# A change to a kernel

A Trainium2 kernel in Tile for eight cores. Each change is traced through the code before it is run; then its result is given, and at the end why.

## The inputs

From the reference program:

~~~python
D_MODEL = 1024
BATCH = 1
SEQ = 512
DEPTH = 1
RET_HEADS = 4
RET_DK = 128
RET_DV = D_MODEL // RET_HEADS
GDN_HEADS = 4
GDN_DK = 128
GDN_DV = D_MODEL // GDN_HEADS
CHUNK = 64
CONV_K = 4
N_GROUPS = 4
EXPERTS_PER_GROUP = 4
TOP_K = 2
D_FF_EXPERT = 512
ROPE_BASE = 10000.0
NORM_EPS = 1e-6
L2_EPS = 1e-6
N_MOD = 6
RET_QK = RET_HEADS * RET_DK
RET_V = RET_HEADS * RET_DV
GDN_QK = GDN_HEADS * GDN_DK
GDN_V = GDN_HEADS * GDN_DV
IN_WIDTHS = (RET_QK, RET_QK, RET_V, RET_V, GDN_QK, GDN_QK, GDN_V, GDN_V, GDN_HEADS, GDN_HEADS, D_MODEL, D_MODEL)
D_IN = sum(IN_WIDTHS)
F32 = jnp.float32
kernel_name = 'hybrid_retention_gdn_hmoe_block'
_drawn_inputs = setup_float32
def setup_float32(seed: int = 0) -> dict:
    key = jax.random.key(0)
    ks = jax.random.split(key, 20)
    L, G, E, F = DEPTH, N_GROUPS, EXPERTS_PER_GROUP, D_FF_EXPERT
    def nrm(k, shape, scale):
        return jax.random.normal(k, shape, F32) * scale
    dt = jnp.exp(jax.random.uniform(ks[8], (L, GDN_HEADS), F32, math.log(1e-3), math.log(1e-1)))
    return {
        'x': nrm(ks[0], (BATCH, SEQ, D_MODEL), 1.0),
        'c': nrm(ks[1], (BATCH, D_MODEL), 1.0),
        'mod_w': nrm(ks[2], (L, D_MODEL, N_MOD * D_MODEL), 0.5 * D_MODEL ** -0.5),
        'mod_b': nrm(ks[3], (L, N_MOD * D_MODEL), 0.02),
        'norm_mix_w': 1.0 + nrm(ks[4], (L, D_MODEL), 0.02),
        'w_in': nrm(ks[5], (L, D_MODEL, D_IN), D_MODEL ** -0.5),
        'gdn_conv_w': nrm(ks[6], (L, CONV_K, 2 * GDN_QK + GDN_V), CONV_K ** -0.5),
        'gdn_a_log': jnp.log(jax.random.uniform(ks[7], (L, GDN_HEADS), F32, 1.0, 16.0)),
        'gdn_dt_bias': dt + jnp.log(-jnp.expm1(-dt)),
        'gdn_norm_w': 1.0 + nrm(ks[9], (L, GDN_DV), 0.02),
        'w_out': nrm(ks[10], (L, D_MODEL, D_MODEL), D_MODEL ** -0.5),
        'norm_ffn_w': 1.0 + nrm(ks[11], (L, D_MODEL), 0.02),
        'w_group': nrm(ks[12], (L, D_MODEL, G), D_MODEL ** -0.5),
        'b_group': nrm(ks[13], (L, G), 0.01),
        'w_router': nrm(ks[14], (L, D_MODEL, G * E), D_MODEL ** -0.5),
        'b_router': nrm(ks[15], (L, G, E), 0.01),
        'w_gate': nrm(ks[16], (L, G, E, D_MODEL, F), D_MODEL ** -0.5),
        'w_up': nrm(ks[17], (L, G, E, D_MODEL, F), D_MODEL ** -0.5),
        'w_down': nrm(ks[18], (L, G, E, F, D_MODEL), F ** -0.5),
        'norm_out_w': 1.0 + nrm(ks[19], (D_MODEL,), 0.02),
    }
def setup_float32(seed=0):
    import zlib
    import numpy as np
    out = dict(_drawn_inputs(seed))
    spreads = {}
    factors = {'mod_b': 2.874,
     'norm_mix_w': 6.74,
     'gdn_norm_w': 8.0,
     'norm_ffn_w': 5.133,
     'b_group': 8.0,
     'b_router': 56.727,
     'norm_out_w': 7.823}
    for name, (base, spread) in spreads.items():
        noise = np.random.default_rng([zlib.crc32(name.encode()), seed]).standard_normal(out[name].shape)
        drawn = base * np.exp(spread * noise) if base else spread * noise
        out[name] = jnp.asarray(drawn.astype(out[name].dtype))
    for name, factor in factors.items():
        out[name] = (out[name] * factor).astype(out[name].dtype)
    return out
def setup_inputs():
    return {k: jnp.asarray(v).astype(jnp.bfloat16) for k, v in setup_float32(0).items()}
~~~

## The kernel

This version passes the check below. Parts that the changes do not touch are left out, as marked.

~~~python
import ml_dtypes
import numpy as np
import concourse.tile as tile
from concourse import mybir, bass
from concourse.kernels.custom_comms.mesh import (
    tile_mesh_allgather_device,
    tile_mesh_alltoall_device,
)
BF = mybir.dt.bfloat16
F32 = mybir.dt.float32
F16 = mybir.dt.float16
AF = mybir.ActivationFunctionType
ALU = mybir.AluOpType
AX = mybir.AxisListType
G8 = [list(range(8))]
T, D, DT = 512, 1024, 8
EPS = 1e-6
RS = 2.0 ** -6
NEG = -1e30
LN10 = float(np.log(1024.0))
OFF = dict(rq=0, rk=512, rv=1024, rg=2048, gq=3072, gk=3584, gv=4096, gz=5120, ga=6144, gb=6148, gta=6152, gtb=7176)
def input_shard_spec():
    c = ("core_a", "core_b", "hbm")
    return {
        "c": (None, c),
        "mod_w": (None, c, None),
        "w_gate": (None, None, None, None, None),
    }
def _tables():
    k = np.arange(128)
    perm = np.zeros((128, 128))
    perm[(k + 64) % 128, k] = 1.0
    i, j = k[None, :], k[:, None]
    bd = ((i // 16) == (j // 16)).astype(np.float64)
    half = 64
    invf = (1.0 / (np.float32(10000.0) ** (np.arange(half, dtype=np.float32) / np.float32(half)))).astype(np.float32)
    ang = (np.arange(T, dtype=np.float32)[:, None] * invf[None, :]).astype(np.float32).astype(np.float64)
    cos = np.tile(np.cos(ang).T, (2, 1))
    sin = np.concatenate([-np.sin(ang).T, np.sin(ang).T], 0)
    x = np.arange(T)[None, :]
    dm = []
    for h in range(4):
# ... lines 43 to 45 left out
    t["f16"] = np.concatenate([np.eye(128), perm, bd, 1.0 - bd, np.tile(1.0 + k[None, :], (128, 1))], 1).astype(np.float16)
    t["rope"] = np.concatenate([cos, sin], 1).astype(np.float16)
    t["bf"] = np.concatenate([np.eye(128), np.where(i > j, 0.0, NEG), np.where(i >= j, 0.0, NEG)], 1).astype(ml_dtypes.bfloat16)
    tp = np.concatenate([3 * np.arange(16) + b for b in range(3)] + [48 + np.arange(16)])
    pm = np.zeros((128, 64))
    pm[tp, np.arange(64)] = 1.0
    t["bf"] = np.concatenate([t["bf"], pm.astype(ml_dtypes.bfloat16)], 1)
    t["f32"] = np.concatenate([np.eye(128), (j <= i), ((i // 2) == (j // 2))], 1).astype(np.float32)
    t["dm"] = np.concatenate(dm, 0).astype(np.float16)
    t["oh"] = np.eye(4).astype(np.float32)
    return t
def kernel(tc, ins, outs):
    nc = tc.nc
    SP = nc.sync
    tabs = {n: nc.inline_tensor(a, name="tab_" + n) for n, a in _tables().items()}
    cm = tc.tile_pool(name="const", bufs=1)
    cp = cm.__enter__()
    ent = [cm]
    def pool(name, bufs=1, space=None):
        kw = {} if space is None else dict(space=space)
        m = tc.tile_pool(name=name, bufs=bufs, **kw)
        p = m.__enter__()
        ent.append(m)
        return p
    p1m = tc.tile_pool(name="ph1", bufs=1)
    p1 = p1m.__enter__()
    p0m = tc.tile_pool(name="ph0", bufs=1)
    p0 = p0m.__enter__()
    pw_ = [p1]
    cur = [cp]
    def tl(shape, dt, name):
        return cur[0].tile(shape, dt, name=name)
    PP = pool("psp", 2, bass.MemoryType.PSUM)
    PG = pool("psg", 4, bass.MemoryType.PSUM)
    PS = pool("pss", 2, bass.MemoryType.PSUM)
    def mm(out, lhsT, rhs, start=True, stop=True):
        return nc.tensor.matmul(out, lhsT, rhs, start=start, stop=stop)
    def pp():
        return PP.tile([128, 512], F32, name="pp")
    def pg():
        return PG.tile([128, 512], F32, name="pg")
    def psm():
        return PS.tile([128, 512], F32, name="pss")
    ET = mybir.EngineType
    def warm(n, w=512):
        p = psm()
        for i in range(n):
            mm(p[:, 0:w], wz[:, 0:128], wz[:].unsqueeze(1).to_broadcast([128, w // 128, 128]))
    order = tc.manual_schedule(engines={ET.Activation, ET.SP, ET.PE, ET.DVE})
    order.__enter__()
    nc.scalar.preload_act_table_set("natural_log_exp_and_others")
    wz = tl([128, 128], BF, "wz")
    nc.vector.memset(wz[:], 0.0)
    xs = p0.tile([128, 4, D], BF, name="xs")
    for i in range(4):
        nc.scalar.dma_start(out=xs[:, i, :], in_=ins["x"][0, i * 128:(i + 1) * 128, :])
    ccol = tl([128, 1], BF, "ccol")
    SP.dma_start(out=ccol[:], in_=ins["c"][:, :].rearrange("o p -> p o"))
    c16 = tl([128, 640], F16, "c16")
    nc.gpsimd.dma_start(out=c16[:, 0:128], in_=tabs["f16"][:, 0:128])
    id16, perm, bd1, nbd1, iota = (c16[:, q * 128:(q + 1) * 128] for q in range(5))
    mw = p1.tile([128, 6144], BF, name="mw")
    SP.dma_start(out=mw[:, 0:2048], in_=ins["mod_w"][0, :, 0:2048])
    pid = SP.partition_id()
    hid = SP.snap(pid // 2)
    jid = SP.snap(pid % 2)
    cbf = tl([128, 448], BF, "cbf")
    SP.dma_start(out=cbf[:], in_=tabs["bf"][:, :])
    idbf, mst, mca = (cbf[:, q * 128:(q + 1) * 128] for q in range(3))
    SP.dma_start(out=c16[:, 128:640], in_=tabs["f16"][:, 128:640])
    vrow = tl([73, 128], BF, "vrow")
    SP.dma_start(out=vrow[0:48, :], in_=ins["mod_b"][0].rearrange("(r p) -> r p", p=128))
    SP.dma_start(out=vrow[48:56, :], in_=ins["norm_mix_w"][0].rearrange("(r p) -> r p", p=128))
    SP.dma_start(out=vrow[56:64, :], in_=ins["norm_ffn_w"][0].rearrange("(r p) -> r p", p=128))
    SP.dma_start(out=vrow[64:72, :], in_=ins["norm_out_w"][:].rearrange("(r p) -> r p", p=128))
    SP.dma_start(out=vrow[72:73, :], in_=ins["gdn_norm_w"][0:1, bass.ds(SP.snap(jid * 128), 128)])
    W = {}
    def wload(n, perv):
        t = pw_[0].tile([128, DT, 128], BF, name="w_" + n)
        off = (pid * 128 + OFF[n]) if perv else (hid * 128 + OFF[n])
        SP.dma_start(out=t[:], in_=ins["w_in"][0, :, bass.ds(SP.snap(off), 128)].rearrange("(a p) c -> p a c", p=128))
        W[n] = t
    wload("gk", False)
    wab = tl([128, DT, 8], BF, "wab")
    SP.dma_start(out=wab[:], in_=ins["w_in"][0, :, 6144:6152].rearrange("(a p) c -> p a c", p=128))
    dtb = tl([128, 8], BF, "dtb")
    nc.gpsimd.memset(dtb[:], 0.0)
    nc.gpsimd.dma_start(out=dtb[:, 0:4], in_=ins["gdn_dt_bias"][0:1, :].to_broadcast([128, 4]))
    alg = tl([128, 4], BF, "alg")
    nc.gpsimd.dma_start(out=alg[:], in_=ins["gdn_a_log"][0:1, :].to_broadcast([128, 4]))
    ohh = tl([128, 4], F32, "ohh")
    SP.dma_start(out=ohh[:], in_=tabs["oh"][bass.ds(hid, 1), :].to_broadcast([128, 4]))
    cw = ins["gdn_conv_w"]
    crow = tl([12, 128], BF, "crow")
    for i, off in ((0, hid * 128), (1, hid * 128 + 512), (2, pid * 128 + 1024)):
        SP.dma_start(out=crow[4 * i:4 * i + 4, :], in_=cw[0, :, bass.ds(SP.snap(off), 128)])
    wload("gq", False)
    wload("gv", True)
    c32 = tl([128, 384], F32, "c32")
    SP.dma_start(out=c32[:], in_=tabs["f32"][:, :])
    id32, triu, pairm = (c32[:, q * 128:(q + 1) * 128] for q in range(3))
    wload("gz", True)
    wload("gtb", True)
    u01 = tl([128, 128], BF, "u01")
    nc.vector.tensor_scalar(u01[:], mst, 0.0, None, op0=ALU.is_ge)
    epst = tl([128, 1], F32, "epst")
    nc.vector.memset(epst[:], EPS)
    onesb = tl([128, 128], BF, "onesb")
    nc.gpsimd.memset(onesb[:], 1.0)
    ones32 = tl([128, 128], F32, "ones32")
    nc.gpsimd.memset(ones32[:], 1.0)
    sg8 = tl([128, 8], F32, "sg8")
    nc.gpsimd.memset(sg8[:, 0:4], 1.0)
    nc.gpsimd.memset(sg8[:, 4:8], -1.0)
    e0 = tl([128, 1], F32, "e0")
    nc.vector.tensor_scalar(e0[:], ccol[:], -80.0, None, op0=ALU.max)
    nc.scalar.activation(e0[:], e0[:], AF.Exp, scale=-1.0)
    nc.vector.tensor_scalar(e0[:], e0[:], 1.0, None, op0=ALU.add)
    nc.vector.reciprocal(e0[:], e0[:])
    sc = tl([128, 1], F16, "sc")
    nc.vector.tensor_mul(sc[:], e0[:], ccol[:])
    def modsend(lo, n, nm):
        pm = psm()
        for q in range(n):
            mm(pm[:, q:q + 1], mw[:, (lo + q) * 128:(lo + q + 1) * 128], sc[:])
        part = cp.tile([128, n], F32, name="mp" + nm)
        nc.scalar.activation(part[:], pm[:, 0:n], AF.Copy)
        allp = cp.tile([128, 8, n], F32, name="ma" + nm)
        tile_mesh_allgather_device(tc, allp[:], part[:], "R p f -> S p R f", replica_groups=G8)
        return allp
    def modrecv(allp, lo, n, nm):
        m = cp.tile([128, n], F32, name="mod" + nm)
        nc.vector.tensor_reduce(out=m[:], in_=allp[:].rearrange("p r f -> p f r"), axis=AX.X, op=ALU.add)
        nc.vector.tensor_add(m[:], m[:], vcol[:, lo:lo + n])
        return m
    cur[0] = p1
    ss = tl([128, 4], F32, "ss")
    sqj = p0.tile([128, D], BF, name="sqj")
    sqk = p0.tile([128, D], BF, name="sqk")
    xh = p0.tile([128, 4, D], F16, name="xh")
    rstd = tl([128, 4], F32, "rstd")
    ssx = tl([128, 2], F32, "ssx")
    def ssq3():
        nc.scalar.activation(sqj[:, 0:512], xs[:, 3, 0:512], AF.Square, accum_out=ssx[:, 0:1])
        nc.vector.scalar_tensor_tensor(sqk[:, 0:512], xs[:, 3, 512:1024], 1.0, xs[:, 3, 512:1024], op0=ALU.mult, op1=ALU.mult, accum_out=ssx[:, 1:2])
        nc.vector.tensor_add(ss[:, 3:4], ssx[:, 0:1], ssx[:, 1:2])
    def ssq(i):
        if i % 2 == 0:
            nc.scalar.activation(sqj[:], xs[:, i, :], AF.Square, accum_out=ss[:, i:i + 1])
        else:
            nc.vector.scalar_tensor_tensor(sqk[:], xs[:, i, :], 1.0, xs[:, i, :], op0=ALU.mult, op1=ALU.mult, accum_out=ss[:, i:i + 1])
    def xnorm(i):
        nc.scalar.activation(rstd[:, i:i + 2], ss[:, i:i + 2], AF.Ln, scale=1.0 / D, bias=epst[:])
        nc.scalar.activation(rstd[:, i:i + 2], rstd[:, i:i + 2], AF.Exp, scale=-0.5)
        for u in (i, i + 1):
            nc.vector.tensor_scalar(xh[:, u, :], xs[:, u, :], rstd[:, u:u + 1], None, op0=ALU.mult)
    warm(10)
    ssq(0)
    mra = modsend(0, 16, "a")
# ... lines 205 to 207 left out
    ssq3()
    warm(18)
    nc.scalar.activation(rstd[:, 2:4], ss[:, 2:4], AF.Ln, scale=1.0 / D, bias=epst[:])
    nc.scalar.activation(rstd[:, 2:4], rstd[:, 2:4], AF.Exp, scale=-0.5)
    m1 = cp.tile([128, 16], F32, name="moda")
    nc.vector.tensor_reduce(out=m1[:], in_=mra[:].rearrange("p r f -> p f r"), axis=AX.X, op=ALU.add)
    for u in (2, 3):
        nc.vector.tensor_scalar(xh[:, u, :], xs[:, u, :], rstd[:, u:u + 1], None, op0=ALU.mult)
    pv = psm()
    pvb = pv[:].bitcast(BF)
    nc.tensor.transpose(pvb[:, 0:73], vrow[0:73, :], idbf[0:73, 0:73])
    vcol = cp.tile([128, 73], F32, name="vcol")
    nc.scalar.activation(vcol[:], pvb[:, 0:73], AF.Copy)
    gnw = vcol[:, 72:73]
    vNO = cp.tile([128, 4, 48, 2], BF, name="vNO")
    nc.gpsimd.tensor_copy(vNO[:], vcol[:, 64:72].rearrange("p (h q) -> p q h", q=4).unsqueeze(2).to_broadcast([128, 4, 48, 2]))
    nc.vector.tensor_add(m1[:], m1[:], vcol[:, 0:16])
    amod = tl([128, 8], F32, "amod")
    nc.vector.scalar_tensor_tensor(amod[:], m1[:, 8:16], 1.0, vcol[:, 48:56], op0=ALU.add, op1=ALU.mult)
    xmT = tl([128, DT, T], F16, "xmT")
    for d2 in range(4):
# ... lines 229 to 233 left out
        for q in range(2):
            d = 2 * d2 + q
            if d % 2 == 0 or d == 7:
                nc.vector.tensor_scalar(xmT[:, d, :], pxv[:, q * 512:(q + 1) * 512], amod[:, d:d + 1], m1[:, d:d + 1], op0=ALU.mult, op1=ALU.add)
            else:
                nc.scalar.activation(xmT[:, d, :], pxv[:, q * 512:(q + 1) * 512], AF.Identity, scale=amod[:, d:d + 1], bias=m1[:, d:d + 1])
    p0m.__exit__(None, None, None)
    p3m = tc.tile_pool(name="ph3", bufs=1)
    pw_[0] = p3m.__enter__()
    cur[0] = cp
    wload("rk", False)
    wload("rq", False)
    rope = cp.tile([128, 2, 512], F16, name="rope")
    SP.dma_start(out=rope[:], in_=tabs["rope"][:, :].rearrange("p (a t) -> p a t", a=2))
    cos, sin = rope[:, 0, :], rope[:, 1, :]
    wload("rg", True)
    wload("gta", True)
    wload("rv", True)
    dmh = tl([128, T], F16, "dmh")
    SP.dma_start(out=dmh[:], in_=tabs["dm"][bass.ds(SP.snap(hid * 128), 128), :])
# ... lines 254 to 281 left out
    def mkdiag(a):
        for i in range(4):
            nc.vector.tensor_scalar(diag[:, a, i, :], id16[:], ccv[:, a * 4 + i:a * 4 + i + 1], None, op0=ALU.mult)
    def projh(n, p, hf):
        for k in range(4 * hf, 4 * hf + 4):
            mm(p[:], W[n][:, k, :], xmT[:, k, :], start=(k == 0), stop=(k == DT - 1))
    def projT(n):
        p = pp()
        projh(n, p, 0)
        projh(n, p, 1)
        return p
    raws = {}
    for n in ("gk", "gq", "gv"):
        r = tl([128, T + 4], F16, "raw" + n)
        nc.gpsimd.memset(r[:, 0:4], 0.0)
        raws[n] = r
    def conv(a, n):
        cpz = pp()
        for i in range(4):
            mm(cpz[:], diag[:, a, i, :], raws[n][:, 1 + i:1 + i + T], start=(i == 0), stop=(i == 3))
        return cpz
    p = projT("gk")
    nc.scalar.activation(raws["gk"][:, 4:], p[:], AF.Copy)
# ... lines 305 to 312 left out
    xabs = tl([128, 4, 8], F32, "xabs")
    nc.vector.scalar_tensor_tensor(xabs[:], xab[:], -1.0, xab[:], op0=ALU.mult, op1=ALU.max)
    lnl = tl([128, 4, 8], F32, "lnl")
    ea = tl([128, 4], F32, "ea")
# ... lines 317 to 321 left out
    nc.vector.tensor_mul(ea[:], ea[:], ohh[:])
    nc.vector.tensor_scalar(ea[:], ea[:], -1.0, None, op0=ALU.mult)
    nohh = tl([128, 4], F32, "nohh")
    nc.vector.tensor_scalar(nohh[:], ohh[:], -1.0, None, op0=ALU.mult)
    sp = tl([128, 4, 8], F32, "sp")
    spa = tl([128, 4, 8], F32, "spa")
    ld = tl([128, 4], F32, "ld")
    lb = tl([128, 4], F32, "lb")
    nc.vector.scalar_tensor_tensor(sp[:], xab[:], 0.0, lnl[:], op0=ALU.max, op1=ALU.add)
    nc.vector.tensor_tensor(spa[:, :, 0:4], sp[:, :, 0:4], ea[:].unsqueeze(1).to_broadcast([128, 4, 4]), op=ALU.mult)
    nc.vector.tensor_reduce(out=ld[:], in_=spa[:, :, 0:4], axis=AX.X, op=ALU.add)
    nc.vector.tensor_tensor(spa[:, :, 4:8], sp[:, :, 4:8], nohh[:].unsqueeze(1).to_broadcast([128, 4, 4]), op=ALU.mult)
    nc.vector.tensor_reduce(out=lb[:], in_=spa[:, :, 4:8], axis=AX.X, op=ALU.add)
    nc.vector.tensor_copy(raws["gq"][:, 4:], p[:])
    pgc = psm()
# ... lines 337 to 346 left out
    cK = tl([128, 4], F32, "cK")
    nc.vector.tensor_scalar(cK[:], g[:, 0:4], -1.0, None, op0=ALU.mult)
    nc.vector.tensor_sub(cols[:, 1, :], g[:, 4:8], g[:, 0:4])
    nc.vector.tensor_copy(cols[:, 2, :], lb[:])
# ... lines 351 to 358 left out
    pks = pg()
    mm(pks[:], onesb[:], ksq[:])
    nc.vector.tensor_mul(qsq[:], qT[:], qT[:])
    pRA = pg()
    for n in range(4):
        s = slice(n * 128, (n + 1) * 128)
        mm(pRA[:, s], cols[:, 0, n:n + 1].to_broadcast([128, 128]), id32[:], True, False)
        mm(pRA[:, s], idbf[:], mst[:], False, True)
    pqs = pg()
    mm(pqs[:], onesb[:], qsq[:])
    knr = tl([128, T], F16, "knr")
    knl = tl([128, T], F32, "knl")
# ... lines 371 to 383 left out
    U = tl([128, T], F16, "U")
# ... lines 385 to 389 left out
    for n in range(4):
        s = slice(n * 128, (n + 1) * 128)
        mm(pRQ2[:, s], g[:, n:n + 1].to_broadcast([128, 128]), id32[:], True, False)
        mm(pRQ2[:, s], idbf[:], mca[:], False, True)
    pt = pg()
    ptv = pt[:].bitcast(F16)
    for n in range(4):
        s = slice(n * 128, (n + 1) * 128)
        nc.tensor.transpose(ptv[:, s], U[:, s], id16[:])
    r4 = lambda t: t.rearrange("p (n t) -> p n t", n=4)
    b4 = lambda t: t.unsqueeze(1).to_broadcast([128, 4, 128])
    Ub = tl([128, T], F16, "Ub")
    nc.vector.tensor_tensor(r4(Ub[:]), r4(U[:]), b4(bd1), op=ALU.mult)
# ... lines 403 to 411 left out
    def bc4(col):
        return col.unsqueeze(2).to_broadcast([128, 4, 128])
    id4 = b4(id16)
    def prod(l, r):
        p = pg()
        for n in range(4):
            s = slice(n * 128, (n + 1) * 128)
            mm(p[:, s], l[:, s], r[:, s])
        return p
    def ev(p, name, eng):
        t = tl([128, T], F16, name)
        if eng == "a":
            nc.scalar.activation(t[:], p[:], AF.Copy)
        else:
            nc.vector.tensor_copy(t[:], p[:])
        return t
    def evadd(p, o, name):
        t = tl([128, T], F16, name)
        nc.vector.tensor_tensor(t[:], p[:], o[:], op=ALU.add)
        return t
    IU = tl([128, T], F16, "IU")
    nc.gpsimd.tensor_tensor(r4(IU[:]), r4(Ub[:]), id4, op=ALU.add)
    eI = tl([128, 4, 128], F16, "eI")
    nc.gpsimd.tensor_tensor(eI[:], id4, bc4(ecol[:, 3, :]), op=ALU.mult)
    ro = {}
    fs = {}
    def f_rope(n, hf):
        if hf == 0:
            fs[n] = pp()
        projh(n, fs[n], hf)
        if hf == 1:
            r = tl([128, T], F16, "rr")
            nc.scalar.activation(r[:], fs[n][:], AF.Copy, scale=1.0 if n == "rk" else 128.0 ** -0.5 * RS)
            fs[n + "r"] = r
    def f_rope2(n):
        r = fs[n + "r"]
        p2 = pp()
        mm(p2[:], perm[:], r[:])
        t1 = tl([128, T], F16, "t1")
        nc.vector.tensor_mul(t1[:], r[:], cos[:])
        t2 = tl([128, T], F16, "t2")
        nc.vector.tensor_tensor(t2[:], p2[:], sin[:], op=ALU.mult)
        o = tl([128, T], F16, "ro" + n)
        nc.vector.tensor_add(o[:], t1[:], t2[:])
        ro[n] = o
    rv = tl([128, 4, 128], F16, "rv")
    def f_rv(hf):
        if hf == 0:
            fs["rv"] = pp()
        pv2 = fs["rv"]
        for i in (2 * hf, 2 * hf + 1):
            for k in range(DT):
                mm(pv2[:, i * 128:(i + 1) * 128], xmT[:, k, i * 128:(i + 1) * 128], W["rv"][:, k, :], start=(k == 0), stop=(k == DT - 1))
        if hf == 1:
            nc.scalar.activation(rv[:], pv2[:].rearrange("p (n t) -> p n t", n=4), AF.Copy)
    sd = []
    def f_score(J):
        w = T - 128 * J
        ps = pp()
        mm(ps[:, 0:w], ro["rk"][:, J * 128:(J + 1) * 128], ro["rq"][:, J * 128:])
        t = tl([128, w], F16, f"sd{J}")
        nc.vector.tensor_tensor(t[:], ps[:, 0:w], dmh[:, 0:w], op=ALU.mult)
        sd.append(t)
    def f_por():
        por = psm()
        for J in range(4):
            mm(por[:, J * 128:], rv[:, J, :], sd[J][:], start=(J == 0), stop=(J == 3))
        fs["por"] = por
    def f_gate(n, nm, hf):
        if hf == 0:
            fs[n] = pp()
        projh(n, fs[n], hf)
        if hf == 1:
            z = tl([128, T], F16, "z0" if n in ("gz", "rg") else "z1")
            if n in ("gz", "rg"):
                nc.scalar.activation(z[:], fs[n][:], AF.Silu)
                fs["z" + nm] = z
            else:
                nc.scalar.activation(z[:], fs[n][:], AF.Tanh, scale=0.5)
                gg = tl([128, T], F16, "gg" + nm)
# ... lines 492 to 494 left out
    def stats(p, nm):
        pay = tl([128, 8, 96], F32, "pay" + nm)
        pays[nm] = pay
        sq = ksq if nm == "B" else qsq
        nc.scalar.activation(sq[:], p[:], AF.Square)
        pq = pg()
        mm(pq[:], onesb[:], sq[:])
        return pq
    def stats2(pq, nm):
        nc.scalar.activation(pays[nm][:, :, 32:96], pq[:].rearrange("p (s t) -> p s t", s=8), AF.Copy)
    def send(p, gg, scal, nm):
        nc.vector.scalar_tensor_tensor(pays[nm][:].bitcast(F16)[:, :, 0:64], p[:].rearrange("p (s t) -> p s t", s=8), scal, gg[:].rearrange("p (s t) -> p s t", s=8), op0=ALU.mult, op1=ALU.mult)
        rec = cp.tile([128, 8, 96], F32, name="rec" + nm)
        tile_mesh_alltoall_device(tc, rec[:], pays[nm][:], replica_groups=G8)
        return rec
    def f_set6():
        nc.scalar.preload_act_table_set("natural_log_exp_and_others")
    def f_mod():
        fs["mrb"] = modsend(16, 32, "b")
    fills = [
        lambda: f_gate("gz", "B", 0), lambda: f_gate("gz", "B", 1),
        lambda: f_gate("gtb", "B", 0), lambda: f_gate("gtb", "B", 1),
        lambda: f_rope("rk", 0), lambda: (f_rope("rk", 1), f_mod()),
        lambda: f_rope("rq", 0), lambda: (f_rope2("rk"), f_rope("rq", 1)),
        lambda: f_gate("rg", "A", 0), lambda: (f_rope2("rq"), f_gate("rg", "A", 1)),
        lambda: f_gate("gta", "A", 0), lambda: f_gate("gta", "A", 1),
        lambda: f_rv(0), lambda: f_rv(1),
        lambda: (f_score(0), f_score(1)), lambda: (f_score(2), f_score(3)),
        lambda: f_por(),
    ]
    def fill(n=1):
        for _ in range(n):
            if fills:
                fills.pop(0)()
# ... lines 529 to 558 left out
    XDT = evadd(prod(V8, P2T), P2T, "XDT")
# ... lines 560 to 565 left out
    YT = ev(prod(Wf, XDT), "YT", "v")
    Y = ev(pY, "Y", "a")
    nc.vector.tensor_tensor(kv[:, :, 0:128], ktm, bc4(ecol[:, 0, :]), op=ALU.mult)
    IYT = tl([128, T], F16, "IYT")
    nc.gpsimd.tensor_tensor(r4(IYT[:]), r4(YT[:]), id4, op=ALU.add)
    fill()
    pY2 = prod(YT, Y)
# ... lines 573 to 580 left out
    Z = tl([128, 4, 256], F16, "Z")
    for hf in range(2):
# ... lines 583 to 587 left out
    QT = evadd(prod(Y4, Q1T), Q1T, "QT")
    fill()
    WU = tl([128, 4, 256], F16, "WU")
    for hf in range(2):
# ... lines 592 to 595 left out
        if hf == 0:
            nc.vector.tensor_copy(WU[:, 0:2, :], pz[:].rearrange("p (n t) -> p n t", n=2))
        else:
            nc.scalar.activation(WU[:, 2:4, :], pz[:].rearrange("p (n t) -> p n t", n=2), AF.Copy)
    pw = pg()
# ... lines 601 to 606 left out
    S = tl([128, 4, 128], F16, "S")
# ... lines 608 to 613 left out
    MT = tl([128, 4, 128], F16, "MT")
# ... lines 615 to 623 left out
    for n in (2, 3):
        pS = pg()
        mm(pS[:, 0:128], kg[:, n - 1, :], WU[:, n - 1, 128:256], True, False)
        mm(pS[:, 0:128], MT[:, n - 1, :], S[:, n - 1, :], False, True)
        nc.vector.tensor_copy(S[:, n, :], pS[:, 0:128])
        if n == 2:
# ... lines 630 to 633 left out
    for n in (1, 2, 3):
        s = slice(n * 128, (n + 1) * 128)
        mm(pvn[:, s], QT[:, s], Z[:, n, 128:256], True, False)
        mm(pvn[:, s], wTn[:, s], S[:, n, :], False, True)
    nc.vector.tensor_copy(vn[:, 1:4, :], pvn[:, 128:512].rearrange("p (n t) -> p n t", n=3))
    fill()
    po = pg()
    for n in range(4):
        s = slice(n * 128, (n + 1) * 128)
        v = WU[:, 0, 128:256] if n == 0 else vn[:, n, :]
        if n > 0:
            mm(po[:, s], S[:, n, :], qg[:, s], True, False)
        mm(po[:, s], v, qk[:, s], n == 0, True)
    def rfac1(rec, nm):
        sv = rec[:, :, 32:96].rearrange("p (h j) t -> p h j t", j=2)
        r = cp.tile([128, 4, 64], F32, name="rf" + nm)
        nc.vector.tensor_tensor(r[:], sv[:, :, 0, :], sv[:, :, 1, :], op=ALU.add)
        return r
    rhs_ = {}
    def rfac2(r, eps, sc2, nm):
        epr = cp.tile([128, 1], F32, name="epr" + nm)
        nc.gpsimd.memset(epr[:], 256.0 * eps * sc2)
        nc.scalar.activation(r[:], r[:], AF.Ln, scale=sc2, bias=epr[:])
        rh = cp.tile([128, 4, 64], F16, name="rh" + nm)
        nc.scalar.activation(rh[:], r[:], AF.Exp, scale=-0.5)
        rhs_[nm] = rh
    def rfac3(rec, nm):
        m = cp.tile([128, 8, 64], F16, name="mf" + nm)
        nc.vector.tensor_tensor(m[:].rearrange("p (h j) t -> p h j t", j=2), rec[:].bitcast(F16)[:, :, 0:64].rearrange("p (h j) t -> p h j t", j=2), rhs_[nm][:].unsqueeze(2).to_broadcast([128, 4, 2, 64]), op=ALU.mult)
        return m
    nwh = tl([128, 1], F32, "nwh")
    nc.vector.tensor_scalar(nwh[:], gnw[:], 8.0, None, op0=ALU.mult)
    pqB = stats(po, "B")
    fill()
    stats2(pqB, "B")
    recB = send(po, fs["ggB"], nwh[:], "B")
    while len(fills) > 3:
        fill()
    f_set6()
    fill()
    rB = rfac1(recB, "B")
    rfac2(rB, EPS * 128.0, 1.0, "B")
    fill()
    mB = rfac3(recB, "B")
    fill()
    pqA = stats(fs["por"], "A")
    stats2(pqA, "A")
    recA = send(fs["por"], fs["ggA"], 8.0 / 512, "A")
    cur[0] = cp
    pxo = psm()
    pxob = pxo[:].bitcast(BF)
    for d in range(DT):
        nc.tensor.transpose(pxob[:, d * 64:(d + 1) * 64], xo[:, d * 128:(d + 1) * 128], idbf[0:64, 0:64])
    xoT = tl([128, 8, 64], BF, "xoT")
    nc.vector.tensor_copy(xoT[:], pxob[:, 0:512].rearrange("p (d t) -> p d t", d=8))
    wr = tl([128, DT, 20], F32, "wr")
    nc.vector.tensor_copy(wr[:], wrb[:])
    m2 = modrecv(fs["mrb"], 16, 32, "b")
    af = tl([128, 8], F32, "af")
    nc.vector.scalar_tensor_tensor(af[:], m2[:, 16:24], 1.0, vcol[:, 56:64], op0=ALU.add, op1=ALU.mult)
    waf = tl([128, DT, 20], F32, "waf")
    nc.vector.tensor_tensor(waf[:], wr[:], af[:].unsqueeze(2).to_broadcast([128, 8, 20]), op=ALU.mult)
    gfh = tl([128, 8], F16, "gfh")
    nc.vector.tensor_copy(gfh[:], m2[:, 24:32])
    phh = [pp(), pp()]
    for d in range(DT):
        for r in range(8):
            mm(phh[d // 4][:, (d % 4) * 64:(d % 4 + 1) * 64], wo[:, r, d * 128:(d + 1) * 128], mB[:, r, :], start=(d % 4 == 0 and r == 0), stop=False)
    rA = rfac1(recA, "A")
    rfac2(rA, EPS * RS * RS, 2.0 ** -18, "A")
    pbr = psm()
    for d in range(DT):
        mm(pbr[0:64, 0:20], m2[:, 8 + d:9 + d].to_broadcast([128, 64]), wr[:, d, :], start=(d == 0), stop=(d == DT - 1))
    pgf = []
    for q in range(2):
        p = pg()
        pgf.append(p)
        for d in range(4):
            mm(p[:, d * 128:(d + 1) * 128], gfh[:, 4 * q + d:4 * q + d + 1].to_broadcast([128, 128]), id16)
    pNO = pg()
    for q in range(4):
        mm(pNO[0:96, q * 128:(q + 1) * 128], vNO[:, q, :, :].rearrange("p t h -> p (t h)"), idbf)
    mA = rfac3(recA, "A")
    GFr = tl([128, D], F16, "GFr")
    NO = tl([96, 512], F32, "NO")
    brs = tl([64, 20], F32, "brs")
    nc.vector.tensor_tensor(brs[:], pbr[0:64, 0:20], brb[:], op=ALU.add)
    p3m.__exit__(None, None, None)
    p1m.__exit__(None, None, None)
    p2m = tc.tile_pool(name="ph2", bufs=1)
    cur[0] = p2m.__enter__()
# ... lines 725 to 731 left out
    hT = cp.tile([128, 8, 64], F32, name="hT")
# ... lines 733 to 735 left out
    for q in range(2):
        for d in range(4 * q, 4 * q + 4):
            for r in range(8):
                mm(phh[q][:, (d % 4) * 64:(d % 4 + 1) * 64], wo[:, r, d * 128:(d + 1) * 128], mA[:, r, :], start=False, stop=(d % 4 == 3 and r == 7))
        for d in range(4 * q, 4 * q + 4):
            nc.vector.scalar_tensor_tensor(hT[:, d, :], phh[q][:, (d % 4) * 64:(d % 4 + 1) * 64], m2[:, d:d + 1], xoT[:, d, :], op0=ALU.mult, op1=ALU.add)
            if d % 2 == 1:
                nc.scalar.activation(hsq[:, d - 1:d + 1, :], hT[:, d - 1:d + 1, :], AF.Square)
    for d in range(DT):
        mm(phs[:, 0:64], onesb[:], hsq[:, d, :], start=(d == 0), stop=(d == DT - 1))
    for d in range(DT):
        mm(pl[0:64, 0:20], hT[:, d, :], waf[:, d, :], start=(d == 0), stop=(d == DT - 1))
    psc = psm()
    for d in range(DT):
        mm(psc[0:64, 0:1], hsq[:, d, :], onesb[:, 0:1], start=(d == 0), stop=(d == DT - 1))
    hr = tl([128, 64], F32, "hr")
    nc.scalar.activation(hr[:], phs[:, 0:64], AF.Ln, scale=1.0 / D, bias=epst[:])
    nc.scalar.activation(hr[:], hr[:], AF.Exp, scale=-0.5)
    def b64(col):
        return col.unsqueeze(2).to_broadcast([128, 8, 64])
    hc = tl([64, 1], F32, "hc")
    for q in range(2):
# ... lines 758 to 776 left out
    for h in range(2):
        nc.gpsimd.tensor_copy(hv[:, :, :, h], hT[:, 4 * h:4 * h + 4, :])
    PL = [(0, 96), (96, 128)]
    def hrows(c):
        py = pg()
        lo, hi = PL[c]
        for q in range(4):
            mm(py[0:hi - lo, q * 128:(q + 1) * 128], hv[:, q, :, :].rearrange("p t h -> p (t h)")[:, lo:hi], id16, start=(q == 0), stop=False)
        return py
    py0 = hrows(0)
    py1 = hrows(1)
    lg = tl([64, 20], F32, "lg")
    nc.vector.scalar_tensor_tensor(lg[:], pl[0:64, 0:20], hc[:], brs[:], op0=ALU.mult, op1=ALU.add)
    gm = tl([64, 1], F32, "gm")
    nc.vector.tensor_reduce(out=gm[:], in_=lg[:, 0:4], axis=AX.X, op=ALU.max)
    ngm = tl([64, 1], F32, "ngm")
    nc.vector.tensor_scalar(ngm[:], gm[:], -1.0, None, op0=ALU.mult)
    eg = tl([64, 4], F32, "eg")
    gs = tl([64, 1], F32, "gs")
# ... lines 796 to 800 left out
    mlf = ml[:].rearrange("p g e -> p (g e)")
    m8 = tl([64, 8], F32, "m8")
    nc.vector.max(m8[:], mlf)
    nm1 = tl([64, 1], F32, "nm1")
    nc.vector.tensor_scalar(nm1[:], m8[:, 0:1], -1.0, None, op0=ALU.mult)
    ex = tl([64, 16], F32, "ex")
    nc.scalar.activation(ex[:], mlf, AF.Exp, bias=nm1[:])
    nc.scalar.preload_act_table_set("silu_and_others")
    den = tl([64, 1], F32, "den")
    cmb = tl([64, 16], F32, "cmb")
    nc.vector.scalar_tensor_tensor(cmb[:], mlf, m8[:, 1:2], ex[:], op0=ALU.is_ge, op1=ALU.mult, accum_out=den[:])
    nc.vector.tensor_mul(den[:], den[:], gs[:])
    nc.vector.reciprocal(den[:], den[:])
    cmbb = tl([64, 16], BF, "cmbb")
    nc.vector.tensor_scalar(cmbb[:], cmb[:], den[:], None, op0=ALU.mult)
    xtok = tl([128, 4, D], BF, "xtok")
    def xtrans(n):
        p = pg() if n % 2 else pp()
        pb = p[:].bitcast(BF)
        for q in range(2):
            for d in range(4):
                k = 4 * q + d
                nc.tensor.transpose(pb[:, k * 128:(k + 1) * 128], xfa[q][:, d, 2 * n:2 * n + 2, :].rearrange("p r t -> p (r t)"), idbf)
        if n % 2:
            nc.vector.tensor_copy(xtok[:, n, :], pb[:, 0:1024])
        else:
            nc.scalar.activation(xtok[:, n, :], pb[:, 0:1024], AF.Copy)
    pct = psm()
    mm(pct[0:16, 0:64], cmbb[:], cbf[0:64, 384:448])
    cpay = tl([16, 64], BF, "cpay")
    nc.vector.tensor_copy(cpay[:], pct[0:16, 0:64])
    crec = tl([2, 8, 64], BF, "crec")
    tile_mesh_alltoall_device(tc, crec[:], cpay[:], "R (S e) t -> S e R t", replica_groups=G8)
    for n in range(4):
        xtrans(n)
    warm(14)
    pcc = psm()
    pccb = pcc[:].bitcast(BF)
    for n in range(4):
        nc.tensor.transpose(pccb[:, 2 * n:2 * n + 2], crec[:, 2 * n:2 * n + 2, :].rearrange("e r t -> e (r t)"), idbf[0:2, 0:2])
    Mk = tl([128, 4, 2], BF, "Mk")
    nc.vector.tensor_scalar(Mk[:].rearrange("p n e -> p (n e)"), pccb[:, 0:8], 0.0, None, op0=ALU.is_gt)
    ccol2 = tl([128, 8], F32, "ccol2")
    nc.vector.tensor_copy(ccol2[:], pccb[:, 0:8])
    ppos = psm()
    mm(ppos[:, 0:8], u01[:], Mk[:].rearrange("p n e -> p (n e)"), True, False)
    for n in range(3):
        mm(ppos[:, 2 * n + 2:8], onesb[:], Mk[:, n, :].unsqueeze(1).to_broadcast([128, 3 - n, 2]), False, n == 2)
    posm = tl([128, 8], F32, "posm")
    nc.vector.scalar_tensor_tensor(posm[:], ppos[:, 0:8], 1.0, Mk[:].rearrange("p n e -> p (n e)"), op0=ALU.add, op1=ALU.mult)
    Sel = tl([128, 4, 2, 128], BF, "Sel")
    SelW = tl([128, 4, 2, 128], BF, "SelW")
    SelWT = tl([128, 2, 4, 8, 16], BF, "SelWT")
    xg = tl([128, DT, 2, 128], BF, "xg")
    actt = tl([128, 2, 4, 128], BF, "actt")
    yy = tl([128, 2, D], BF, "yy")
    yb0 = tl([128, 6, 512], BF, "yb0")
    yb1 = tl([128, 2, 512], BF, "yb1")
    def epass(c0, C, first):
        pos = posm
        if c0:
            pos = tl([128, 8], F32, f"pos{c0}")
            nc.vector.tensor_scalar(pos[:], posm[:], -float(c0), None, op0=ALU.add)
        for n in range(4):
            for e in range(2):
                nc.vector.tensor_scalar(Sel[:, n, e, 0:C], iota[:, 0:C], pos[:, 2 * n + e:2 * n + e + 1], None, op0=ALU.is_equal)
        for n in range(4):
            for e in range(2):
                nc.gpsimd.tensor_scalar(SelW[:, n, e, 0:C], iota[:, 0:C], pos[:, 2 * n + e:2 * n + e + 1], ccol2[:, 2 * n + e:2 * n + e + 1], op0=ALU.is_equal, op1=ALU.mult)
        for k2 in range(4):
            p = pg() if k2 % 2 else pp()
            for q in range(2):
                k = 2 * k2 + q
                for n in range(4):
                    mm(p[:, q * 2 * C:(q + 1) * 2 * C], xtok[:, n, k * 128:(k + 1) * 128], Sel[:, n, :, 0:C], start=(n == 0), stop=(n == 3))
            pv_ = p[:, 0:4 * C].rearrange("p (q e c) -> p q e c", q=2, e=2)
            if k2 % 2:
                nc.vector.tensor_copy(xg[:, 2 * k2:2 * k2 + 2, :, 0:C], pv_)
            else:
                nc.scalar.activation(xg[:, 2 * k2:2 * k2 + 2, :, 0:C], pv_, AF.Copy)
        for e in range(2):
            pgt, put = pp(), pg()
            for p, w in ((pgt, wg), (put, wu)):
                for f in range(4):
                    for k in range(DT):
                        mm(p[:, f * C:(f + 1) * C], w[e][:, k, f * 128:(f + 1) * 128], xg[:, k, e, 0:C], start=(k == 0), stop=(k == DT - 1))
            sgt = tl([128, 512], BF, f"sgt{e}{c0}")
            nc.scalar.activation(sgt[:, 0:4 * C], pgt[:, 0:4 * C], AF.Silu)
            nc.vector.tensor_tensor(actt[:, e, :, 0:C], put[:, 0:4 * C].rearrange("p (f c) -> p f c", f=4), sgt[:, 0:4 * C].rearrange("p (f c) -> p f c", f=4), op=ALU.mult)
        for e in range(2):
            p = psm()
            pb = p[:].bitcast(BF)
            for n in range(4):
                nc.tensor.transpose(pb[0:C, n * 128:(n + 1) * 128], SelW[:, n, e, 0:C], idbf)
            nc.scalar.activation(SelWT[0:C, e].rearrange("c v r a -> c r v a"), pb[0:C, 0:512].rearrange("c (r v a) -> c r v a", r=8, v=4), AF.Copy)
        for e in range(2):
            for hf in range(2):
                p = pp() if hf else pg()
                for f in range(4):
                    mm(p[0:C, :], actt[:, e, f, 0:C], wd[e][:, f, hf * 512:(hf + 1) * 512], start=(f == 0), stop=(f == 3))
                nc.vector.tensor_tensor(yy[0:C, e, hf * 512:(hf + 1) * 512], p[0:C, :], GFr[0:C, hf * 512:(hf + 1) * 512], op=ALU.mult)
    def scat(b, hf, C, first):
        yb = yb1 if b == 3 else yb0
        p = pp() if hf else pg()
        for e in range(2):
            mm(p[:], SelWT[0:C, e, b].rearrange("c r a -> c (r a)"), yy[0:C, e, hf * 512:(hf + 1) * 512], start=(e == 0), stop=(e == 1))
        o = yb[:, (b % 3) * 2 + hf, :]
        if not first:
            nc.vector.tensor_tensor(o, p[:], o, op=ALU.add)
        elif hf:
            nc.scalar.activation(o, p[:], AF.Copy)
        else:
            nc.vector.tensor_copy(o, p[:])
    epass(0, 128, True)
    for b in range(4):
        for hf in range(2):
            scat(b, hf, 128, True)
    epass(128, 64, False)
    for b in range(4):
        for hf in range(2):
            scat(b, hf, 64, False)
    nc.scalar.preload_act_table_set("natural_log_exp_and_others")
    ov = outs[0][0].rearrange("s d -> (s d)").rearrange("(r p f) -> p r f", r=8, f=512)
    def ysend(c, yb):
        yr = tl([PL[c][1] - PL[c][0], 8, 512], BF, f"yr{c}")
        tile_mesh_alltoall_device(tc, yr[:], yb[:], "R (S a) u c -> S (a u) R c", replica_groups=G8)
        return yr
    def ysum(c, yr, py):
        n = PL[c][1] - PL[c][0]
        for r in range(8):
            mm(py[0:n, :], idbf[0:n, 0:n], yr[:, r, :], start=False, stop=(r == 7))
    def final(c, py):
        n = PL[c][1] - PL[c][0]
        fsq = tl([n, 512], BF, f"fsq{c}")
        fs_ = tl([n, 1], F32, f"fs{c}")
        nc.scalar.activation(fsq[:], py[0:n, :], AF.Square, accum_out=fs_[:])
        pf = psm()
        mm(pf[0:n, 0:1], pairm[0:n, 0:n], fs_[:])
        fr = tl([n, 1], F32, f"fr{c}")
        nc.scalar.activation(fr[:], pf[0:n, 0:1], AF.Ln, scale=1.0 / D, bias=epst[0:n, :])
        nc.scalar.activation(fr[:], fr[:], AF.Exp, scale=-0.5)
        fo = tl([n, 512], BF, f"fo{c}")
        nc.vector.scalar_tensor_tensor(fo[:], py[0:n, :], fr[:], NO[0:n, :], op0=ALU.mult, op1=ALU.mult)
        oa = tl([n, 8, 512], BF, f"oa{c}")
        tile_mesh_allgather_device(tc, oa[:], fo[:], "R p f -> S p R f", replica_groups=G8)
        return oa
    yr0 = ysend(0, yb0)
    yr1 = ysend(1, yb1)
    ysum(0, yr0, py0)
    warm(2)
    oa0 = final(0, py0)
    warm(3)
    SP.dma_start(out=ov[0:48, :, :], in_=oa0[0:48, :, :])
    SP.dma_start(out=ov[48:96, :, :], in_=oa0[48:96, :, :])
    ysum(1, yr1, py1)
    oa1 = final(1, py1)
    SP.dma_start(out=ov[96:112, :, :], in_=oa1[0:16, :, :])
    nc.scalar.dma_start(out=ov[112:128, :, :], in_=oa1[16:32, :, :])
    order.__exit__(None, None, None)
    for m in reversed(ent):
        m.__exit__(None, None, None)
~~~

## The check

Each version is built for the chip and then run in the instruction-level simulator with its race detector on. The run must end, and the outputs must be finite and agree with the reference within bounds. A version can fail by a data race, a semaphore race, a deadlock, NaN or inf, wrong values, a read of memory that it has not written, or a refusal by the build. The simulator fills memory that was never written with NaN and refuses most reads of bytes that still belong to an earlier tile. Tile gives a tile its slot at its first write; tiles of one tag take their slots in the order in which the code first writes them, while other ready work may be reordered; a deadlock over slots is found when the kernel is built. The race detector takes semaphore waits and drains, with what follows from them, as order. Queue order serves between TensorE's matmuls and transposes, except in the row-tile case below; on another engine it does not order a compute instruction's write after an earlier compute instruction's read, whatever the distance. It also counts as data races, when nothing orders them, two engines on one PSUM bank and 32-partition quadrant, reads included; two matmuls from different row tiles of one tiling mode into one bank and quadrant; and two Pool instructions in which different Q7 cores both read or both write the same 16 partitions, the cores being counted from each operand's start partition. A wait on an engine's compute instruction covers its earlier compute instructions. Most reads of SBUF or PSUM bytes last written under another tensor's name are refused, padding included.

## Change 1, to the kernel above

~~~diff
--- before.py
+++ after.py
@@ -146,8 +146,6 @@
     id32, triu, pairm = (c32[:, q * 128:(q + 1) * 128] for q in range(3))
     wload("gz", True)
     wload("gtb", True)
-    u01 = tl([128, 128], BF, "u01")
-    nc.vector.tensor_scalar(u01[:], mst, 0.0, None, op0=ALU.is_ge)
     epst = tl([128, 1], F32, "epst")
     nc.vector.memset(epst[:], EPS)
     onesb = tl([128, 128], BF, "onesb")
@@ -680,6 +678,8 @@
     stats2(pqA, "A")
     recA = send(fs["por"], fs["ggA"], 8.0 / 512, "A")
     cur[0] = cp
+    u01 = tl([128, 128], BF, "u01")
+    nc.vector.tensor_scalar(u01[:], mst, 0.0, None, op0=ALU.is_ge)
     pxo = psm()
     pxob = pxo[:].bitcast(BF)
     for d in range(DT):
@@ -833,7 +833,7 @@
     tile_mesh_alltoall_device(tc, crec[:], cpay[:], "R (S e) t -> S e R t", replica_groups=G8)
     for n in range(4):
         xtrans(n)
-    warm(14)
+    warm(2)
     pcc = psm()
     pccb = pcc[:].bitcast(BF)
     for n in range(4):
@@ -846,7 +846,13 @@
     mm(ppos[:, 0:8], u01[:], Mk[:].rearrange("p n e -> p (n e)"), True, False)
     for n in range(3):
         mm(ppos[:, 2 * n + 2:8], onesb[:], Mk[:, n, :].unsqueeze(1).to_broadcast([128, 3 - n, 2]), False, n == 2)
+    for n in range(4):
+        mm(ppos[:, 8:10], onesb[:], Mk[:, n, :], n == 0, n == 3)
     posm = tl([128, 8], F32, "posm")
+    posk = tl([128, 8], F32, "posk")
+    sgts = [tl([128, 512], BF, f"sgt{e}") for e in range(2)]
+    cmx = tl([1, 1], F32, "cmx")
+    cnt = tl([1, 1], mybir.dt.int32, "cnt")
     nc.vector.scalar_tensor_tensor(posm[:], ppos[:, 0:8], 1.0, Mk[:].rearrange("p n e -> p (n e)"), op0=ALU.add, op1=ALU.mult)
     Sel = tl([128, 4, 2, 128], BF, "Sel")
     SelW = tl([128, 4, 2, 128], BF, "SelW")
@@ -859,14 +865,17 @@
     def epass(c0, C, first):
         pos = posm
         if c0:
-            pos = tl([128, 8], F32, f"pos{c0}")
+            pos = posk
             nc.vector.tensor_scalar(pos[:], posm[:], -float(c0), None, op0=ALU.add)
         for n in range(4):
             for e in range(2):
                 nc.vector.tensor_scalar(Sel[:, n, e, 0:C], iota[:, 0:C], pos[:, 2 * n + e:2 * n + e + 1], None, op0=ALU.is_equal)
+        if first:
+            nc.vector.tensor_reduce(out=cmx[:], in_=ppos[0:1, 8:10], axis=AX.X, op=ALU.max)
+            nc.vector.tensor_copy(cnt[:], cmx[:])
         for n in range(4):
             for e in range(2):
-                nc.gpsimd.tensor_scalar(SelW[:, n, e, 0:C], iota[:, 0:C], pos[:, 2 * n + e:2 * n + e + 1], ccol2[:, 2 * n + e:2 * n + e + 1], op0=ALU.is_equal, op1=ALU.mult)
+                nc.vector.tensor_scalar(SelW[:, n, e, 0:C], iota[:, 0:C], pos[:, 2 * n + e:2 * n + e + 1], ccol2[:, 2 * n + e:2 * n + e + 1], op0=ALU.is_equal, op1=ALU.mult)
         for k2 in range(4):
             p = pg() if k2 % 2 else pp()
             for q in range(2):
@@ -884,7 +893,7 @@
                 for f in range(4):
                     for k in range(DT):
                         mm(p[:, f * C:(f + 1) * C], w[e][:, k, f * 128:(f + 1) * 128], xg[:, k, e, 0:C], start=(k == 0), stop=(k == DT - 1))
-            sgt = tl([128, 512], BF, f"sgt{e}{c0}")
+            sgt = sgts[e]
             nc.scalar.activation(sgt[:, 0:4 * C], pgt[:, 0:4 * C], AF.Silu)
             nc.vector.tensor_tensor(actt[:, e, :, 0:C], put[:, 0:4 * C].rearrange("p (f c) -> p f c", f=4), sgt[:, 0:4 * C].rearrange("p (f c) -> p f c", f=4), op=ALU.mult)
         for e in range(2):
@@ -911,14 +920,21 @@
             nc.scalar.activation(o, p[:], AF.Copy)
         else:
             nc.vector.tensor_copy(o, p[:])
+    def scats(C, first):
+        for b in range(4):
+            for hf in range(2):
+                scat(b, hf, C, first)
     epass(0, 128, True)
-    for b in range(4):
-        for hf in range(2):
-            scat(b, hf, 128, True)
-    epass(128, 64, False)
-    for b in range(4):
-        for hf in range(2):
-            scat(b, hf, 64, False)
+    scats(128, True)
+    nmax = nc.values_load(cnt[0:1, 0:1], min_val=0, max_val=512)
+    with tc.If(nmax > 128):
+        epass(128, 64, False)
+        scats(64, False)
+        with tc.If(nmax > 192):
+            for c0 in (192, 320, 448):
+                C = 64 if c0 == 448 else 128
+                epass(c0, C, False)
+                scats(C, False)
     nc.scalar.preload_act_table_set("natural_log_exp_and_others")
     ov = outs[0][0].rearrange("s d -> (s d)").rearrange("(r p f) -> p r f", r=8, f=512)
     def ysend(c, yb):
~~~

### Trace

1. The diff, hunk by hunk.
 - `u01`, [128,128] BF: its tile and its DVE compare move from the start to just after `cur[0] = cp`.
 - `warm(14)` becomes `warm(2)`, fewer dummy matmuls into one `pss` tile.
 - Four matmuls go into `ppos[:, 8:10]`. `posk`, `sgts`, `cmx` (F32 [1,1]) and `cnt` (int32 [1,1]) are declared.
 - In `epass`, `pos{c0}` becomes `posk`; a reduce and a copy make `cnt`; `SelW` moves from Pool to DVE; `sgt{e}{c0}` becomes `sgts[e]`.
 - `scats` wraps the scatter loops. `nmax` is loaded from `cnt`; the second pass goes under `tc.If(nmax > 128)`, and three further passes under a nested `tc.If(nmax > 192)`.

2. `u01`. Is `mst` still alive, and is the pool the same? `mst` is a slice of `cbf`, made with `tl` while `cur[0]` is `cp`, and `cp` is not closed before the end. At the new place `cur[0] = cp` stands on the line above, so `u01` stays in the const pool. The only reader is `mm(ppos[:, 0:8], u01[:], ...)`, traced much later. The value is unchanged: 0 becomes 1 and -1e30 becomes 0. The write comes before the read, under the same name.

3. `warm(2)`. `p = psm()` is written twice, at columns 0:512, with start and stop both true, from `wz`, which is memset at the start. Nothing reads it. Only idle filling is lost; no semaphore or later wait depends on the dropped matmuls.

4. `ppos` written bits. Could the new group damage the old one in the same bank? The old order is 0:8 with start, then 2:8 (n=0), 4:8 (n=1) and 6:8 (n=2, stop). Then 8:10 starts with n=0. By the Trainium skill's PSUM page, a first matmul clears the bank's written-bits but leaves the data, and the 0:8 group receives no later matmul. Columns 8:10 then accumulate n=0..3: n=0 overwrites and sets bits, n=1..3 add. The counts of the two local experts come out on every partition, at most 512, exact in fp32. All are TensorE, in queue order, from one full-array tile. The data in 0:8 survive.

5. Lifetime of `ppos`. The reduce reads `ppos[0:1, 8:10]` inside the first `epass`, after eight `Sel` writes. `pss` has two slots: `pcc` in one, `ppos` in the other. In `epass` the next `psm()` calls are the two transpose tiles; e=0 takes `pcc`'s slot, whose readers `Mk` and `ccol2` come earlier, and e=1 takes `ppos`'s slot, whose last reader is the reduce. Does the reduce wait on anything after that transpose? It needs only the ppos matmuls; the `Sel` and `SelW` writes need no such slot. There is no cycle.

6. `cmx` and `cnt`. The reduce has one PSUM input, fp32 in and out, max over the free axis, on VectorE: legal. The copy goes from F32 to int32 in SBUF. Each is written in full before its read: `cmx` by the reduce, `cnt` by `nc.vector.tensor_copy(cnt[:], cmx[:])`. The second is a same-engine read after write, which the skill says the drain does not make safe; the framework tracks the dependency and emits the wait. `values_load` reads exactly the one written word, and 0..512 bounds every possible count.

7. `SelW` on DVE. Operands: `iota` F16 in SBUF, pointer scalars `pos` and `ccol2`, both F32, output BF. The skill requires two pointer scalars to share a dtype; they do. All start at partition 0, so no quadrant mismatch arises. The rewrite of `SelW` in a later pass follows PE transposes that read it, a tracked cross-engine dependency. With this move no Pool compute is left inside the pass.

8. `posk` and `sgts`. `sgts[e]` is first written in pass 0 by the Silu, columns 0:512 for C=128. A pass with C=64 writes and reads 0:256 only. `posk` is first written inside the outer If, all eight columns, and every reader of it is in the same pass. Nested passes overwrite it after earlier DVE reads, again tracked. Could `posk` be read unwritten when the If is skipped? All its uses are inside the If, so no.

9. Space. Four 1 KiB `sgt` tiles become two, `pos128` is replaced by `posk` of the same size, and `cmx` and `cnt` are tiny. Use shrinks.

10. Passes and the conditions. Pass 0 covers positions 1..128, c0=128 covers 129..192, and the nested ones 193..320, 321..448 and 449..512. If the count is at most 128, the skipped pass would add only zeros: its `Sel` matches nothing. Hence skipping keeps the values. At 129..192 the work equals the former second pass. The largest slice is C=128, inside `iota[:, 0:128]`; the c0=448 pass uses C=64. Trips of `scats`: b=0 uses `yb0` 0:2, b=2 uses `yb0` 4:6, b=3 uses `yb1` 0:2; `first` is False, so it adds onto written data.

11. Slots under the If. `py0` and `py1` hold two of four `psg` slots to the end; the passes cycle the other two. `put` takes a pg slot and is freed by the `actt` multiply; `psp` rotates likewise. These tiles are opened and consumed inside the block, and `py0`/`py1` are untouched by it. No collective lies under either If, so cores that branch differently still meet in the same collectives.

12. Order across the branch. `ysend` reads `yb0` after blocks that may or may not run. A wait counting only increments inside a skipped block would hang. The framework schedules an If as a discrete unit and generates all semaphores, so the join belongs to it; whether `manual_schedule` accepts an If is not shown. The activation tables: Silu was preloaded before pass 0, and the ln/exp preload comes after the If on both paths.

13. Weighing. No fault was found in values, slots, bits or operands. The riskiest new access is the register load of `cnt` feeding the nested If while slots and semaphores continue past it; it is closed by the `cnt` copy that precedes it and by the framework's own handling of If blocks. The forecast is a pass, with the remaining doubt on the control flow.

Verdict before the run: it passes the check (chance of passing: 76 in 100).

### Result

The version deadlocked.

~~~text
concourse.bass_interp.DeadlockException: Deadlock detected!
Tile pg_1708 (needed by I-1680, BassTileConditionalBlock from kernel.py::930) is waiting for a slot of tag 'pg' (without tag= or offset=, a tile's tag is its name) of pool 'psg' (bufs=4); only 2 of that tag's slots are held (by pg_1279, pg_1284), but this control-flow block can't start until as many are free as its body uses.
If the tiles on a line above must be live at the same time, raise bufs= for their tag or give some of them another tag.
Core 0, ins I-2726, InstLoadActFuncSet from kernel.py::938 deadlocked waiting for instruction I-1680, BassTileConditionalBlock from kernel.py::930 to start in instruction I-2726
Core 0, ins I-2732, InstRemoteDMABroadcastHostgenTriggerAnt from custom_comms/mesh.py::144 deadlocked waiting for instruction I-1929, InstTensorTensor from kernel.py::918 to complete in instruction I-2732
Core 0, ins I-2732, InstRemoteDMABroadcastHostgenTriggerAnt from custom_comms/mesh.py::144 deadlocked waiting for instruction I-2697, InstTensorTensor from kernel.py::918 to complete in instruction I-2732
Core 0, ins I-2732, InstRemoteDMABroadcastHostgenTriggerAnt from custom_comms/mesh.py::144 deadlocked waiting for instruction I-2701, InstTensorTensor from /
~~~

## Trying a fix

The block I-1680 at line 930, `with tc.If(nmax > 128):`, needs `pg_1708` and cannot start until tag `pg` of `psg` has as many free slots as its body uses. Two of four are held, by `pg_1279` and `pg_1284`; these are likely `py0` and `py1`, written by `hrows` and closed only by `ysum` after the block. Every pass in the body opens more than two `pg` tiles, and rotation does not lower the count. Line 938's I-2726 waits for I-1680; I-2732 waits for line 918's I-1929 and I-2697. The fourth line is cut after I-2701. The new `tc.If` sets it off. A repair must leave no `pg` tile live across it. All eight PSUM banks are allotted, so `bufs` cannot grow; `hv` and `id16` allow `hrows` to run after the join.

~~~diff
--- before.py
+++ after.py
@@ -784,6 +784,4 @@
             mm(py[0:hi - lo, q * 128:(q + 1) * 128], hv[:, q, :, :].rearrange("p t h -> p (t h)")[:, lo:hi], id16, start=(q == 0), stop=False)
         return py
-    py0 = hrows(0)
-    py1 = hrows(1)
     lg = tl([64, 20], F32, "lg")
     nc.vector.scalar_tensor_tensor(lg[:], pl[0:64, 0:20], hc[:], brs[:], op0=ALU.mult, op1=ALU.add)
@@ -961,4 +959,6 @@
         tile_mesh_allgather_device(tc, oa[:], fo[:], "R p f -> S p R f", replica_groups=G8)
         return oa
+    py0 = hrows(0)
+    py1 = hrows(1)
     yr0 = ysend(0, yb0)
     yr1 = ysend(1, yb1)
~~~

With both `hrows` calls after the join, all four `pg` slots can be free when the outer block starts, and the passes before the nested block consume their own tiles. Each `py` group still begins with its q=0 matmul and closes in `ysum`, so the sums stay the same. `hv` merely lives longer. The remaining risk is a second fault behind this one, in the nested block or the register load, neither of which has run. A pass is likelier than not. Chance of passing: 73 in 100.

The patched version passed the check.

The run confirms that moving both `hrows` calls cures the fault, and so that `py0` and `py1` were the two holders; the patched version was not run on a chip. It gives up starting them before the passes. Each pass opens ten `pg` tiles, yet four slots suffice. "must leave no `pg` tile live" is too strict: a body using two slots would also fit. Whether either branch ran is not shown.

## Why change 1 failed

The rule is the message's: a conditional block starts only when, for each tag whose live tiles it leaves untouched, as with `pg` here, as many slots are free as its body uses. It comes from the scheduling of an If as one unit. Before the change the second pass was straight-line code, whose `pg()` calls rotated through the two slots that `py0` and `py1` left. The holders are freed after `ysum` and `final`, which need the exchanged `yb0` and `yb1` and so stand behind the block.

On a chip. The build stops while the instructions are being ordered, so no program exists and nothing reaches a chip.

The trace in hindsight. Step 11 went wrong. It counted the held slots correctly, "`py0` and `py1` hold two of four `psg` slots to the end". Its next words, "the passes cycle the other two", are false for the passes under the If: they assume unchecked that a block may start on the two slots left, as straight-line code may. Its remark that `py0` and `py1` "are untouched by it" is true and names the trouble: untouched, they stay held across the block.

The printed code held the numbers: `PG = pool("psg", 4, ...)`, two live tiles, and, in the first conditional `epass` alone, two `pg()` calls in the `k2` loop, two as `put` and two for the `hf == 0` down products, with four more in `scats`. Those ten are calls, not slots, but nothing in them holds the body to two. The same comparison was due for `pp` and `pss`, with two slots each. The unit rule for If blocks was quoted in step 12 but not applied to slots.

Step 13 placed the risk in the register load, which the patched version keeps. Its "No fault was found in values, slots, bits or operands" is false for slots and carries step 11's error into the verdict.

To carry over. To be compared, when code that allocates tiles is put under `tc.If`, are, for each tag, the slots the whole body uses with those left free by tiles that are live across the block and that the body leaves untouched, because the block needs them all before it starts.
